# A change to a kernel

A Trainium2 kernel in raw Bass. Each change is traced through the code before it is run; then its result is given, and at the end why.

## The inputs

From the reference program:

~~~python
D_MODEL = 1024
BATCH = 1
SEQ = 128
DEPTH = 2
DEC_BATCH = 1
DEC_SEQ = 256
PAST_LEN = 128
GRID_W = 64
HEAD_DIM = 64
N_HEADS_NA = 8
WIN_ROWS = 8
WIN_COLS = 16
N_HEADS_SWA = 4
N_KV_SWA = 2
SWA_RADIUS = 128
SWA_BLOCK = 128
N_HEADS_RET = 4
RET_CHUNK = 128
CTX_Q_BLOCK = 128
WIDTH_NA = N_HEADS_NA * HEAD_DIM
WIDTH_SWA = N_HEADS_SWA * HEAD_DIM
WIDTH_KV_SWA = N_KV_SWA * HEAD_DIM
WIDTH_RET = N_HEADS_RET * HEAD_DIM
IN_SPLITS = (WIDTH_NA, WIDTH_NA, WIDTH_NA, WIDTH_SWA, WIDTH_KV_SWA, WIDTH_KV_SWA,
             WIDTH_RET, WIDTH_RET, WIDTH_RET, WIDTH_RET, D_MODEL, D_MODEL, D_MODEL)
IN_COLS = sum(IN_SPLITS)
N_GROUPS = 4
EXPERTS_PER_GROUP = 4
N_EXPERTS = N_GROUPS * EXPERTS_PER_GROUP
TOP_K_EXPERT = 2
D_EXPERT = D_MODEL // 4
ROPE_BASE = 10000.0
EPS = 1e-6
kernel_name = "hybrid_dit_natten_swa_retention_hmoe_step"
F32 = jnp.float32
~~~

The reference program's inputs, by name, type and shape:

~~~text
x_prompt: float32 [1, 128, 1024]
x_sample: float32 [1, 256, 1024]
c: float32 [1, 1024]
cache_na_k: float32 [1, 2, 8, 128, 64]
cache_na_v: float32 [1, 2, 8, 128, 64]
cache_swa_k: float32 [1, 2, 2, 128, 64]
cache_swa_v: float32 [1, 2, 2, 128, 64]
state_ret: float32 [1, 2, 2, 4, 64, 64]
c_ctx: float32 [1024]
ada_w: float32 [2, 1024, 6144]
ada_b: float32 [2, 6144]
norm1_g: float32 [2, 1024]
norm2_g: float32 [2, 1024]
w_in: float32 [2, 1024, 6144]
na_rpb: float32 [2, 8, 15, 31]
swa_sink: float32 [2, 4]
ret_decay: float32 [2, 2, 4]
ret_norm_g: float32 [2, 256]
w_br_na: float32 [2, 512, 1024]
w_br_swa: float32 [2, 256, 1024]
w_br_ret: float32 [2, 256, 1024]
w_out: float32 [2, 1024, 1024]
router_group_w: float32 [2, 1024, 4]
router_group_b: float32 [2, 4]
router_expert_w: float32 [2, 1024, 16]
router_expert_b: float32 [2, 16]
w_gate: float32 [2, 16, 1024, 256]
w_up: float32 [2, 16, 1024, 256]
w_down: float32 [2, 16, 256, 1024]
final_norm_g: float32 [1024]
~~~

## The kernel

This version passes the check below. Parts that the changes do not touch are left out, as marked.

~~~python
from contextlib import ExitStack
import numpy as np
import concourse.bass as bass
from concourse import mybir
F32 = mybir.dt.float32
U32 = mybir.dt.uint32
I32 = mybir.dt.int32
ALU = mybir.AluOpType
ACT = mybir.ActivationFunctionType
AX_X = mybir.AxisListType.X
P = 128
D = 1024
DEPTH = 2
TILES = 3
TOK = TILES * P
KT = D // P
GRID_W = 64
HD = 64
HEADS_NA, HEADS_SWA, KV_SWA, HEADS_RET = 8, 4, 2, 4
WIN_COLS, WIN_ROWS = 16, 8
RPB_W = 2 * WIN_COLS - 1
RPB = (2 * WIN_ROWS - 1) * RPB_W
GRID_ROWS = 256 // GRID_W
N_EXP, N_GRP, D_EXP = 16, 4, 256
IN_COLS = 6144
EPS = 1e-6
NEG = -1e30
EXTRA = 5
BLOCKS = N_EXP + EXTRA
QA, KA, VA, QS, KS, VS, QR, KR, VR, GR = 0, 512, 1024, 1536, 1792, 1920, 2048, 2304, 2560, 2816
Z_COLS = 3072
CH = 256
SLOTS = 4
Z_CHUNKS = Z_COLS // CH
G_CHUNKS = (IN_COLS - Z_COLS) // CH
LAYER_CHUNKS = 6 * 4 + Z_CHUNKS + G_CHUNKS + 4 + 4 + 2 * N_EXP + N_EXP
SLOT_LOADS = 16 * LAYER_CHUNKS // SLOTS
BIAS_W = P + 6 * GRID_W + P
C_IDENT, C_COS, C_SIN = 0, 128, 192
C_COLMASK = 256
C_SWAMASK = 320
C_POS = 1088
C_IOTA = 1092
C_TURN = 1108
C_BEFORE = 1236
C_ONE = 1364
C_BLOCK = 1365
C_IOTA5 = 1381
C_END = 1461
C_MASKF, C_MASKB, C_DIFFF, C_DIFFB = 1461, 1589, 1717, 1845
C_ALL = 1973
# ... lines 52 to 86 left out
def build(nc, a, out):
    ctx = ExitStack()
    with ctx:
        def sb(name, shape):
            return ctx.enter_context(nc.sbuf_tensor(name, shape, F32))
        def sem(name):
            return ctx.enter_context(nc.semaphore(name))
# ... lines 94 to 121 left out
        bias = biasT[:, :].rearrange("p (h c) -> p h c", c=BIAS_W)
        oT = biasT[:, 0:KT * TOK].rearrange("p (b n) -> p b n", n=TOK)
        gb = sb("gb", [P, 2, D])
        mrow = sb("mrow", [2, 2 * D])
        work = sb("work", [P, 15 * 256])
        sbuf_s = work[:, 0:3072].rearrange("p (g h c) -> p g h c", g=2, h=4)
        pT = work[:, 3072:3840].rearrange("p (b c) -> p b c", b=2)
# ... lines 129 to 138 left out
        cond = sb("cond", [P, KT, 2])
# ... lines 140 to 168 left out
        nmx = sb("nmx", [P, 2, 4])
        den = sb("den", [P, 2, 4])
        rden = sb("rden", [P, 2, 4])
        sk = sb("sk", [P, 2, 4])
# ... lines 173 to 175 left out
        slot_i = ctx.enter_context(nc.sbuf_tensor("slot_i", [P, 2, TILES], U32))
        extra_i = ctx.enter_context(nc.sbuf_tensor("extra_i", [1, 8], I32))
        fing = biasT[:, 0:D]
        ps = ctx.enter_context(nc.psum_tensor("ps", [P, 8, 512], F32))
        ident = cst[:, C_IDENT:C_IDENT + P]
        init_loaded = sem("init_loaded")
        INIT_LOADS = 7
        SMALL_L = 16 * 27
# ... lines 184 to 189 left out
        adab_loaded = sem("adab_loaded")
        ADA = 12
        ada_row = sem("ada_row")
        mod_psum, MODP = sem("mod_psum"), 2
        mod_ready, MODR = sem("mod_ready"), 4
        gb_psum, GB = sem("gb_psum"), 8
        gb_ready = sem("gb_ready")
        x_ready, XR = sem("x_ready"), 2
        ssq_ready, SSQ = sem("ssq_ready"), 6
        pool_step = sem("pool_step")
        POOL_L = 3
# ... lines 201 to 208 left out
        KV_L = 5 * 16
        rot_act = sem("rot_act")
        rot_dve = sem("rot_dve")
        RD = 6
# ... lines 213 to 217 left out
        BIAS_L = 2 + HEADS_NA
        s_psum, SU = sem("s_psum"), 36
        s_ready = sem("s_ready")
        nmax_ready, NG = sem("nmax_ready"), 9
        exp_ready = sem("exp_ready")
        sink_exp = sem("sink_exp")
        pt_psum = sem("pt_psum")
        pT_ready = sem("pT_ready")
        pv_done = sem("pv_done")
# ... lines 227 to 243 left out
        GT = 24
# ... lines 245 to 278 left out
        DVE_CHAIN = 132
# ... lines 280 to 283 left out
        GROUPS = [(t, kind) for t in range(TILES) for kind in range(3)]
        SCALED = (0, 1, 2, 3, 8, 9, 13, 14)
        POSITION = [0, 2, 1, 3]
        SEG = {}
        n = 0
        for name, count in (("ada0", 8), ("z", Z_CHUNKS), ("g", G_CHUNKS), ("ada2", 4), ("br", 4), ("out", 4),
                            ("ada3", 8), ("ada5", 4), ("moe", 3 * N_EXP)):
            SEG[name] = n
            n += count
        BR_EXTRA = 32
        SLOT_LAYER = SLOT_LOADS + BR_EXTRA
        def moe_seq(u):
            return 0 if u < 0 else 2 + 3 * u
        def moe_down_seq(u):
            return 3 * (u + 1) + 4
        def blocks(l, i, u):
            return l * N_EXP + i * 4 + (u + 1)
        passed = sem("passed")
        def wait_apart(eng, semaphore, value):
            eng.wait_ge(semaphore, value)
            eng.sem_inc(passed, 1)
        INTER = {1: (3, 0), 2: (4, 1)}
# ... lines 306 to 318 left out
            def put(slot, src, l, seq):
                sp.wait_ge(chunk_done, l * LAYER_CHUNKS + (seq + 1))
                sp.dma_start(ring[:, slot] if src.shape[1] == KT else
                             ring[:, slot].rearrange("p k c -> p (k c)").rearrange("p (j n) -> p j n", n=D),
                             src).then_inc(slot_loaded[slot], 16)
            with sp.Fori(0, DEPTH) as l:
                seq = [0]
                def columns(w, first, count, rows="(p k) c -> p k c"):
                    base = seq[0]
                    with sp.Fori(0, count // SLOTS) as i:
                        for s in range(SLOTS):
                            col = sp.snap(i * (SLOTS * CH) + (first + s * CH))
                            kw = {"k": KT} if rows.startswith("(p k)") else {"p": P}
                            src = w[bass.ds(l, 1)].rearrange("a r c -> (a r) c").rearrange(rows, **kw)[:, :, bass.ds(col, CH)]
                            put(s, src, l, i * SLOTS + (base + s))
                    seq[0] += count
# ... lines 335 to 348 left out
                def expert(name, e, slot, i, n):
                    w = a[name].rearrange("l e r c -> (l e) r c")[bass.ds(e, 1)]
                    w = w.rearrange("a (p j) c -> p (a j) c", j=2) if name == "w_down" else \
                        w.rearrange("a (p k) c -> p (a k) c", k=KT)
                    put(slot, w, l, i * 12 + (SEG["moe"] + n))
# ... lines 354 to 356 left out
                def step(i, u):
                    n = moe_seq(u)
                    e = sp.snap(l * N_EXP + i * 4 + (u + 1))
                    expert("w_gate", e, n % SLOTS, i, n)
                    expert("w_up", e, (n + 1) % SLOTS, i, n + 1)
                    before = sp.snap(l * N_EXP + i * 4 + u)
                    expert("w_down", before, (n + 2) % SLOTS, i, n + 2)
# ... lines 364 to 391 left out
        def _(pe):
            def loaded(seg, l, i, s, more=0):
                first = 16 * (SEG[seg] // SLOTS + 1 + more) + (BR_EXTRA if SEG[seg] >= SEG["br"] else 0)
                pe.wait_ge(slot_loaded[s], l * SLOT_LAYER + i * 16 + first)
            def columns_of_mod(l, section, which):
                pe.wait_ge(ada_row, l * ADA + 2 * section + 4 + 1)
                for sec in range(2):
                    for k in range(KT):
                        mm = pe.matmul(ps[:, 4, (sec * KT + k) * 2:(sec * KT + k) * 2 + 2],
                                       mrow[0:2, sec * D + k:(sec + 1) * D:KT], cst[0:2, C_IDENT:C_IDENT + 2],
                                       start=True, stop=True)
                mm.then_inc(mod_psum, 1)
            def broadcast_gate(l, section):
                pe.wait_ge(ada_row, l * ADA + 2 * section + 2 + 1)
                for cnd in range(2):
                    for half in range(2):
                        pe.matmul(ps[:, 4 + 2 * cnd + half, :], cst[0:2, C_IDENT + cnd:C_IDENT + cnd + 1].to_broadcast([2, P]),
                                  mrow[0:2, half * 512:(half + 1) * 512], start=True, stop=True).then_inc(gb_psum, 1)
            def norm_transposes(l, which):
                pe.wait_ge(mod_ready, l * MODR + 2 * which + 2)
                pe.wait_ge(xn_ready, l * XN + 3 * which + 3)
                for k in range(KT):
                    for t in range(TILES):
                        mm = pe.transpose(ps[:, k, t * P:(t + 1) * P], xn[:, t, k:D:KT], ident)
                    mm.then_inc(xT_psum, 1)
                pe.wait_ge(hT_dve, l * HT + 8 * which + 8)
                wait_apart(pe, hT_act, l * HT + 8 * which + 8)
            pe.wait_ge(init_loaded, 16 * INIT_LOADS)
            pe.wait_ge(init_dve, 3)
            with pe.Fori(0, DEPTH) as l:
                def ada_rows(seg, section, count, b0=0):
                    wait_apart(pe, ada_row, l * ADA + 2 * section + 1)
                    with pe.Fori(0, count) as i:
                        pe.wait_ge(ada_row, l * ADA + i * 2 + 2 * section + 1)
                        for s in range(SLOTS):
                            loaded(seg, l, i, s)
                            for k in range(KT):
                                mm = pe.matmul(ps[0:2, b0 + s // 2, (s % 2) * CH:(s % 2 + 1) * CH], cond[:, k, :],
                                               ring[:, s, k, :], start=(k == 0), stop=(k == KT - 1))
                            mm.then_inc(chunk_done, 1)
                pe.wait_ge(x_ready, l * XR + 1)
                ada_rows("ada0", 0, 2)
                columns_of_mod(l, 0, 0)
                norm_transposes(l, 0)
                with pe.Fori(0, Z_CHUNKS // SLOTS) as i:
                    for s in range(SLOTS):
                        loaded("z", l, i, s)
                        b = 3 * (s % 2)
                        if s % 2 == 0:
                            pe.wait_ge(zt_dve, l * ZD + i * 2 + s // 2 + 1)
# ... lines 442 to 482 left out
                def heads_of(g):
                    t, kind = GROUPS[g]
                    for j in range(4):
                        if kind < 2:
                            h = 4 * kind + j
                            hp, qb, kb, cb = HD * (h % 2), h // 2, 4 + h // 2, h // 2
                            v0, vc = VA + h * HD, h
                        else:
                            pos = POSITION[j]
                            hp, qb, kb, cb = HD * (pos % 2), 8 + pos // 2, 10, 4
                            v0, vc = VS + (j // 2) * HD, 8 + j // 2
                        yield t, j, hp, qb, kb, cb, v0, vc
# ... lines 495 to 507 left out
                def prob_transposes(g, j):
                    t = GROUPS[g][0]
                    u = 4 * g + j
                    pe.wait_ge(exp_ready, l * SU + (u + 1))
                    if u >= 2:
                        pe.wait_ge(pT_ready, l * SU + (u - 1))
                    for c in range(1 if t == 0 else 3):
                        mm = pe.transpose(ps[:, 4 + u % 2, c * P:(c + 1) * P], sbuf_s[:, g % 2, j, c * P:(c + 1) * P], ident)
                    mm.then_inc(pt_psum, 1)
# ... lines 517 to 532 left out
                for g in range(NG):
# ... lines 534 to 536 left out
                    for j in range(4):
                        if j < 3:
                            prob_transposes(g, j + 1)
                        values(g, j)
                pe.wait_ge(o_ready, l * NG + NG)
                pe.wait_ge(kd_ready, l * 4 + 4)
                for i, t in enumerate((0, 0, 1, 2)):
# ... lines 544 to 584 left out
                            pe.wait_ge(gate_ready, l * GT + i * 8 + (b + 1))
                            for k in range(KT):
                                mm = pe.matmul(ps[:, b, 0:TOK], ring[:, s, k, j * P:(j + 1) * P], hT[:, k, :],
                                               start=(k == 0), stop=(k == KT - 1))
                            mm.then_inc(gate_psum if j == 0 else chunk_done, 1)
                pe.wait_ge(gate_ready, l * GT + GT + 8)
                ada_rows("ada2", 2, 1)
                broadcast_gate(l, 2)
                for j in range(KT):
                    s = j // 2
                    b = 3 * (j % 2)
                    if j % 2 == 0:
                        first = 16 * (SEG["br"] // SLOTS) + 48
# ... lines 598 to 613 left out
                    for t in range(TILES):
                        for k in range(KT):
                            mm = pe.matmul(ps[:, 3 * (s % 2) + t, 0:CH], zT[:, k, t * P:(t + 1) * P], ring[:, s, k, :],
                                           start=(k == 0), stop=(k == KT - 1))
                    mm.then_inc(chunk_done, 1)
                pe.wait_ge(out_read, l * 4 + 4)
                ada_rows("ada3", 3, 2)
                columns_of_mod(l, 3, 1)
                norm_transposes(l, 1)
                for t in range(TILES):
                    for k in range(KT):
                        mm = pe.matmul(ps[:, 0, t * 20:(t + 1) * 20], hT[:, k, t * P:(t + 1) * P], rw[:, k, :],
                                       start=(k == 0), stop=(k == KT - 1))
                mm.then_inc(lo_psum, 1)
                for t in range(TILES):
# ... lines 629 to 636 left out
                    pe.matmul(ps[:, 0, 64 + 16 * t:80 + 16 * t], cst[:, C_BEFORE:C_BEFORE + P], hotsum[:, t, :],
                              start=(t == 0), stop=True)
                for t in range(TILES):
                    mm = pe.matmul(ps[:, 0, 112:128], ones, hotsum[:, t, :], start=(t == 0), stop=(t == TILES - 1))
                mm.then_inc(rank_psum, 1)
                pe.wait_ge(h2_ready, l * TILES + TILES)
                ada_rows("ada5", 5, 1, 2)
                broadcast_gate(l, 5)
                def inputs_turned(i, u):
                    buf = (u + 1) % 4
                    pe.wait_ge(xg_loaded[buf], l * 64 + i * 16 + 16 * ((u + 1) // 4 + 1))
                    if u >= 0:
                        pe.wait_ge(hg_act, blocks(l, i, u))
                        pe.wait_ge(hg_dve, blocks(l, i, u))
                    for k in range(KT):
                        mm = pe.transpose(ps[:, k // 4, (k % 4) * P:(k % 4 + 1) * P], xg[:, buf, k * P:(k + 1) * P], ident)
                    mm.then_inc(xgT_psum, 1)
# ... lines 654 to 666 left out
                def activations_turned(i, u):
                    pe.wait_ge(a_made, blocks(l, i, u) + 2)
                    for j in range(2):
                        mm = pe.transpose(ps[:, 4, j * P:(j + 1) * P], act_a[:, (u + 1) % 2, j:CH:2], ident)
                    mm.then_inc(aT_psum, 1)
                def down(i, u, last=False):
                    pe.wait_ge(aTs_ready, blocks(l, i, u) + 1)
                    pe.wait_ge(y_act, blocks(l, i, u) + 1)
                    pe.wait_ge(y_dve, blocks(l, i, u) + 1)
                    n = 11 if last else moe_down_seq(u)
                    loaded("moe", l, i * 3, n % SLOTS, n // SLOTS)
                    w = ring[:, n % SLOTS].rearrange("p k c -> p (k c)").rearrange("p (j n) -> p j n", n=D)
                    for half in range(2):
                        for j in range(2):
                            mm = pe.matmul(ps[:, 5 + half, :], aTs[:, (u + 1) % 2, j, :], w[:, j, half * 512:(half + 1) * 512],
                                           start=(j == 0), stop=(j == 1))
                        mm.then_inc(y_psum if half == 0 else chunk_done, 1)
                pe.wait_ge(ada_row, l * ADA + ADA + 1)
                pe.wait_ge(gb_ready, l * GB + GB)
                inputs_turned(0, -1)
# ... lines 687 to 735 left out
        def _(dve):
            count = [0]
            def link(ins):
                count[0] += 1
                ins.then_inc(dve_chain, 1)
            def linked(l):
                dve.wait_ge(dve_chain, l * DVE_CHAIN + count[0])
            def bcast(ap, shape, axis):
                return ap.unsqueeze(axis).to_broadcast(shape)
# ... lines 745 to 752 left out
            dve.wait_ge(init_dve, 2)
            dve.tensor_scalar(cond[:, :, :], cond[:, :, :], 0.5, None, ALU.mult).then_inc(init_dve, 1)
            dve.wait_ge(act_init, 3)
            dve.scalar_tensor_tensor(out=lg[:, :], in0=lgt[:, 0, :], scalar=0.0, in1=lgt[:, 3, :],
# ... lines 757 to 774 left out
            dve.tensor_tensor(decv, decv, back, ALU.add).then_inc(init_dve, 1)
            dve.wait_ge(init_dve, 14)
            with dve.Fori(0, DEPTH) as l:
                def done(seg, n):
                    dve.wait_ge(chunk_done, l * LAYER_CHUNKS + (SEG[seg] + SLOTS) + n)
                def ada_rows(seg, which, count, b0=0):
                    wait_apart(dve, adab_loaded, l * 64 + 16 * (which + 1))
                    with dve.Fori(0, count) as i:
                        for b in range(2):
                            done(seg, i * SLOTS + 2 * (b + 1))
                            row = mrow[0:2, bass.ds(i * D + b * 512, 512)]
                            dve.tensor_tensor(row, row, ps[0:2, b0 + b, :], ALU.add).then_inc(ada_row, 1)
                def modulation_columns(which):
                    dve.wait_ge(mod_psum, l * MODP + which + 1)
                    dve.wait_ge(gains_loaded, l * 32 + 32)
                    v = ps[:, 4, 0:32].rearrange("p (s k c) -> p s k c", s=2, c=2)
                    dve.tensor_copy(shift[:, :, :], v[:, 0]).then_inc(mod_ready, 1)
                    dve.scalar_tensor_tensor(out=scale[:, :, :], in0=v[:, 1], scalar=1.0,
                                             in1=bcast(gain[:, which, :], [P, KT, 2], 2),
                                             op0=ALU.add, op1=ALU.mult).then_inc(mod_ready, 1)
                def norm(which):
                    dve.wait_ge(rstd_ready, l * RS + which + 1)
                    for t in range(TILES):
                        dve.tensor_scalar(xn[:, t, :], x[:, t, :], rstd[:, t:t + 1], None, ALU.mult).then_inc(xn_ready, 1)
                    dve.wait_ge(mod_ready, l * MODR + 2 * which + 2)
                    for k in range(0, KT, 2):
                        dve.wait_ge(xT_psum, l * XT + 8 * which + k + 1)
                        for c, (n0, n1) in enumerate(((0, P), (P, TOK))):
                            dve.tensor_scalar(hT[:, k, n0:n1], ps[:, k, n0:n1], scale[:, k, c:c + 1], shift[:, k, c:c + 1],
                                              ALU.mult, ALU.add).then_inc(hT_dve, 1)
                ada_rows("ada0", 0, 2)
                modulation_columns(0)
                norm(0)
                with dve.Fori(0, Z_CHUNKS // SLOTS) as i:
                    for s in (0, 2):
                        done("z", i * SLOTS + (s + 1))
                        dve.tensor_copy(zt[:, :, bass.ds(i * (SLOTS * CH) + s * CH, CH)],
                                        ps[:, 0:3, 0:CH]).then_inc(zt_dve, 1)
                for h in range(HEADS_NA):
                    dve.wait_ge(bias_psum, l * HEADS_NA + h + 1)
# ... lines 815 to 843 left out
                def maxima(g):
                    t, kind = GROUPS[g]
                    if g >= 2:
                        dve.wait_ge(pt_psum, l * SU + 4 * (g - 1))
                    for j in range(4):
                        wait_apart(dve, s_psum, l * SU + 4 * g + j + 1)
                        w = P if t == 0 else 384
                        h = 4 * kind + j if kind < 2 else 0
# ... lines 852 to 855 left out
                        dve.tensor_tensor_reduce(sbuf_s[:, g % 2, j, 0:w], ps[:, (4 * g + j) % 4, 0:w], add, 1.0, NEG,
                                                 ALU.add, ALU.max, mx[:, g % 2, j:j + 1]).then_inc(s_ready, 1)
                    dve.wait_ge(s_ready, l * SU + 4 * g + 4)
                    if kind == 2:
                        link(dve.tensor_tensor(mx[:, g % 2, :], mx[:, g % 2, :], sink[:, :], ALU.max))
                        linked(l)
                        link(dve.tensor_scalar(nmx[:, g % 2, :], mx[:, g % 2, :], -1.0, None, ALU.mult))
                        linked(l)
                        dve.tensor_tensor(sk[:, g % 2, :], sink[:, :], nmx[:, g % 2, :], ALU.add).then_inc(nmax_ready, 1)
                    else:
                        dve.tensor_scalar(nmx[:, g % 2, :], mx[:, g % 2, :], -1.0, None, ALU.mult).then_inc(nmax_ready, 1)
# ... lines 867 to 885 left out
                def diagonal(bank, i, par):
                    v = ps[par * HD:(par + 1) * HD, bank, :].rearrange("p (i b e) -> p i b e", i=2, b=2)
                    return v[:, i, :, par * HD:(par + 1) * HD]
# ... lines 889 to 902 left out
                def by_parity(ap, n):
                    return ap.rearrange("p (b r n) -> p r b n", b=2, n=n)
# ... lines 905 to 914 left out
                def head_view(ap):
                    return ap.rearrange("p (h d) -> p h d", d=HD)
# ... lines 917 to 976 left out
                for s in range(4):
# ... lines 978 to 985 left out
                    dve.wait_ge(out_read, l * 4 + s + 1)
                    ins = dve.tensor_tensor(x[:, :, cols], x[:, :, cols], tmp, ALU.add)
                    if s < 3:
                        link(ins)
                    else:
                        ins.then_inc(x_ready, 1)
                ada_rows("ada3", 2, 2)
                modulation_columns(1)
                linked(l)
                dve.wait_ge(x_ready, l * XR + 1 + 1)
                norm(1)
                iota16 = cst[:, C_IOTA:C_IOTA + 16]
                iota4 = cst[:, C_IOTA:C_IOTA + 4]
                def one_hot(values, n, iota, maximum, tmp, idx, out_hot):
                    link(dve.tensor_reduce(maximum, values, AX_X, ALU.max))
                    linked(l)
                    link(dve.tensor_tensor(tmp, values, bcast(maximum, [P, TILES, n], 2), ALU.is_equal))
                    linked(l)
                    link(dve.scalar_tensor_tensor(out=tmp, in0=tmp, scalar=-99.0, in1=bcast(iota, [P, TILES, n], 1),
                                                  op0=ALU.mult, op1=ALU.add))
                    linked(l)
                    link(dve.tensor_reduce(idx, tmp, AX_X, ALU.min))
                    linked(l)
                    link(dve.tensor_tensor(out_hot, tmp, bcast(idx, [P, TILES, n], 2), ALU.is_equal))
                    linked(l)
# ... lines 1011 to 1090 left out
                def inputs_copied(i, u):
                    dve.wait_ge(xgT_psum, blocks(l, i, u) + 1)
                    dve.tensor_copy(hgT[:, (u + 1) % 2, 4:8, :].rearrange("p k n -> p (k n)"), ps[:, 1, :]).then_inc(hg_dve, 1)
                def activated(i, u):
                    par = (u + 1) % 2
                    dve.wait_ge(th_ready, blocks(l, i, u) + 1)
                    dve.scalar_tensor_tensor(out=act_t[:, par], in0=act_t[:, par], scalar=1.0, in1=ps[:, 2 + par, 0:CH],
                                             op0=ALU.add, op1=ALU.mult).then_inc(e_mul, 1)
                    dve.wait_ge(e_mul, blocks(l, i, u) + 1)
                    done("moe", i * 12 + moe_seq(u) + 2)
                    dve.tensor_tensor(act_a[:, par], act_t[:, par], ps[:, 2 + par, CH:2 * CH], ALU.mult).then_inc(a_made, 1)
                def activations_copied(i, u):
                    dve.wait_ge(aT_psum, blocks(l, i, u) + 1)
                    dve.tensor_copy(aTs[:, (u + 1) % 2].rearrange("p j n -> p (j n)"), ps[:, 4, 0:CH]).then_inc(aTs_ready, 1)
                def output_copied(i, u, last=False):
                    buf = (u + 1) % 4
                    done("moe", i * 12 + (11 if last else moe_down_seq(u)) + 1)
                    dve.wait_ge(y_free, blocks(l, i, u) + 1)
                    dve.tensor_copy(yb[:, buf, 512:D], ps[:, 6, :]).then_inc(y_dve, 1)
                inputs_copied(0, -1)
                activated(0, -1)
                inputs_copied(0, 0)
                with dve.Fori(0, 3) as i:
                    for u in range(4):
                        activated(i, u)
                        activations_copied(i, u - 1)
                        inputs_copied(i, u + 1)
                        output_copied(i, u - 1)
                for u in range(3):
                    activated(3, u)
                    activations_copied(3, u - 1)
                    if u < 2:
                        inputs_copied(3, u + 1)
                    output_copied(3, u - 1)
                activations_copied(3, 2)
                output_copied(3, 2, last=True)
                wait_apart(dve, routed, l + 1)
                extra = dve.value_load(extra_i[0:1, 0:1], min_val=0, max_val=EXTRA)
                with dve.If(extra > 0):
                    wait_apart(dve, y_free, l * N_EXP + N_EXP + 4)
                    with dve.Fori(0, EXTRA) as n:
# ... lines 1132 to 1136 left out
                        dve.wait_ge(ov_m, l * EXTRA + n + 1)
                        dve.tensor_tensor(act_a[:, 0], act_t[:, 0], ps[:, 2, CH:2 * CH], ALU.mult).then_inc(ov_a, 1)
                        dve.wait_ge(ov_aT, l * EXTRA + n + 1)
                        dve.tensor_copy(aTs[:, 0].rearrange("p j n -> p (j n)"), ps[:, 4, 0:CH]).then_inc(ov_as, 1)
                        dve.wait_ge(ov_y, l * EXTRA + n + 1)
                        dve.tensor_copy(yb[:, 0].rearrange("p (h c) -> p h c", h=2), ps[:, 5:7, :]).then_inc(ov_ye, 1)
# ... lines 1143 to 1147 left out
                for t in range(TILES):
# ... lines 1149 to 1158 left out
                    else:
                        ins.then_inc(x_ready, 1)
                linked(l)
                dve.wait_ge(x_ready, l * XR + XR + 1)
                assert count[0] == DVE_CHAIN, count[0]
            dve.wait_ge(rstd_ready, DEPTH * RS + 1)
# ... lines 1165 to 1169 left out
        def _(act):
            act.wait_ge(init_loaded, 16 * INIT_LOADS)
            act.activation(condt[:, :, :], condr[:, :, :], ACT.Tanh, scale=0.5).then_inc(act_init, 1)
            act.wait_ge(init_dve, 1)
            act.activation(lgt[:, 2, :], lgt[:, 1, :], ACT.Exp, scale=-1.0).then_inc(act_init, 1)
            act.wait_ge(act_init, 2)
            act.activation(lgt[:, 3, :], lgt[:, 2, :], ACT.Ln, bias=1.0).then_inc(act_init, 1)
            act.wait_ge(init_dve, 10)
            act.activation(qdec[:, :, :, :], qdec[:, :, :, :], ACT.Exp).then_inc(act_init, 1)
            act.activation(kdec[:, :, :, :], kdec[:, :, :, :], ACT.Exp).then_inc(act_init, 1)
            act.activation(cdec[:, :, :, :], cdl[:, :, :, :], ACT.Exp).then_inc(act_init, 1)
# ... lines 1181 to 1188 left out
            def squares(ready):
                act.wait_ge(*ready)
                for t in range(TILES):
                    act.activation(xn[:, t, :], x[:, t, :], ACT.Square, accum_out=ssq[:, t:t + 1]).then_inc(ssq_ready, 1)
            with act.Fori(0, DEPTH) as l:
                def done(seg, n):
                    act.wait_ge(chunk_done, l * LAYER_CHUNKS + (SEG[seg] + SLOTS) + n)
# ... lines 1196 to 1215 left out
                for rp in range(2):
                    for h in range(HEADS_NA):
# ... lines 1218 to 1220 left out
                        act.dma_start(bias_turned[rp * GRID_W:(rp + 1) * GRID_W, h, :].rearrange("p (s c) -> p s c", s=6),
                                      src).then_inc(small_loaded, 16)
                def norm(which):
                    act.wait_ge(mod_ready, l * MODR + 2 * which + 2)
                    for k in range(1, KT, 2):
                        act.wait_ge(xT_psum, l * XT + 8 * which + k + 1)
                        for c, (n0, n1) in enumerate(((0, P), (P, TOK))):
                            act.activation(hT[:, k, n0:n1], ps[:, k, n0:n1], ACT.Identity, scale=scale[:, k, c:c + 1],
                                           bias=shift[:, k, c:c + 1]).then_inc(hT_act, 1)
                def gate_rows(which, factor):
                    for n in range(4):
                        act.wait_ge(gb_psum, l * GB + 4 * which + n + 1 + 1)
                        act.activation(gb[:, n // 2, (n % 2) * 512:(n % 2 + 1) * 512], ps[:, 4 + n, :], ACT.Copy,
                                       scale=factor).then_inc(gb_ready, 1)
                squares((x_ready, l * XR + 1))
                norm(0)
                with act.Fori(0, Z_CHUNKS // SLOTS) as i:
                    for s in (1, 3):
                        done("z", i * SLOTS + (s + 1))
                        act.activation(zt[:, :, bass.ds(i * (SLOTS * CH) + s * CH, CH)], ps[:, 3:6, 0:CH],
                                       ACT.Copy).then_inc(zt_act, 1)
                act.wait_ge(bias_psum, l * HEADS_NA + HEADS_NA)
                act.wait_ge(zt_dve, l * ZD + ZD + 1)
                act.wait_ge(zt_act, l * ZD + ZD + 1)
                act.activation(rot[:, 0, 0:256].rearrange("p (ha hb i) -> p hb ha i", ha=2, hb=2),
                               zt[:, 0, QS:QS + 256].rearrange("p (hb ha i) -> p hb ha i", ha=2, hb=2), ACT.Copy).then_inc(rot_act, 1)
                act.activation(rot[:, 0, 256:384], zt[:, 0, KS:KS + P], ACT.Copy).then_inc(rot_act, 1)
                for u in range(1, TP, 2):
                    act.wait_ge(t_psum, l * TP + u + 1)
                    if u == 9:
                        act.activation(kcT[:, 4, :], ps[:, 1, 0:P], ACT.Copy).then_inc(t_act, 1)
                        continue
                    v = u if u < 8 else u - 2
                    act.activation(qkT[:, v, :], ps[:, u % 8, 0:TOK], ACT.Copy,
                                   scale=HD ** -0.5 if v in SCALED else 1.0).then_inc(t_act, 1)
                act.activation(tgr, zt[:, :, GR:GR + 256], ACT.Tanh, scale=0.5).then_inc(tgr_ready, 1)
                def exps(g):
                    t, kind = GROUPS[g]
                    w = P if t == 0 else 384
                    act.wait_ge(nmax_ready, l * NG + g + 1)
                    for j in range(4):
                        act.activation(sbuf_s[:, g % 2, j, 0:w], sbuf_s[:, g % 2, j, 0:w], ACT.Exp,
                                       bias=nmx[:, g % 2, j:j + 1], accum_out=den[:, g % 2, j:j + 1]).then_inc(exp_ready, 1)
                    if kind == 2:
                        act.activation(sk[:, g % 2, :], sk[:, g % 2, :], ACT.Exp).then_inc(sink_exp, 1)
                def copies(g):
                    t = GROUPS[g][0]
                    w = P if t == 0 else 384
                    for j in range(4):
                        u = 4 * g + j
                        act.wait_ge(pt_psum, l * SU + u + 1)
                        if u >= 2:
                            act.wait_ge(pv_done, l * SU + u - 1)
                        act.activation(pT[:, u % 2, 0:w], ps[:, 4 + u % 2, 0:w], ACT.Copy).then_inc(pT_ready, 1)
                exps(0)
                for g in range(NG):
                    if g + 1 < NG:
                        exps(g + 1)
                    copies(g)
                for j in range(1, KT, 2):
                    act.wait_ge(ot_psum, l * KT + j + 1)
                    act.activation(oT[:, j, :], ps[:, j, 0:TOK], ACT.Copy).then_inc(ot_act, 1)
                with act.Fori(0, G_CHUNKS // SLOTS) as i:
                    for b in range(8):
                        if b % 2 == 0:
# ... lines 1286 to 1293 left out
                for t in range(TILES):
                    act.wait_ge(h2_psum, l * TILES + t + 1)
                    act.activation(xn[:, t, :].rearrange("p (h c) -> p h c", h=2), ps[:, 2 + 2 * t:4 + 2 * t, :],
                                   ACT.Copy).then_inc(h2_ready, 1)
                act.wait_ge(router_sub, l * 2 + 1)
                act.activation(r4[:, 2], r4[:, 2], ACT.Exp).then_inc(router_exp, 1)
                act.wait_ge(router_sub, l * 2 + 2)
                act.activation(r1[:, 4, :], r1[:, 4, :], ACT.Exp).then_inc(router_exp, 1)
                gate_rows(1, 1.0)
                def inputs_copied(i, u):
                    act.wait_ge(xgT_psum, blocks(l, i, u) + 1)
                    act.activation(hgT[:, (u + 1) % 2, 0:4, :].rearrange("p k n -> p (k n)"), ps[:, 0, :],
                                   ACT.Copy).then_inc(hg_act, 1)
                def gate_tanh(i, u):
                    par = (u + 1) % 2
                    if u >= 0:
                        act.wait_ge(a_made, blocks(l, i, u))
                    done("moe", i * 12 + moe_seq(u) + 2)
                    act.activation(act_t[:, par], ps[:, 2 + par, 0:CH], ACT.Tanh, scale=0.5).then_inc(th_ready, 1)
                def output_copied(i, u):
                    buf = (u + 1) % 4
                    act.wait_ge(y_psum, blocks(l, i, u) + 1)
                    act.wait_ge(y_free, blocks(l, i, u) + 1)
                    act.activation(yb[:, buf, 0:512], ps[:, 5, :], ACT.Copy).then_inc(y_act, 1)
                inputs_copied(0, -1)
                gate_tanh(0, -1)
# ... lines 1320 to 1353 left out
            def root(n, ready, src, mid, dst, width, mean, signal):
                wait_apart(pool, *ready)
                pool.tensor_scalar(mid[:, :], src[:, :], 1.0 / mean, EPS, ALU.mult, ALU.add).then_inc(pool_step, 1)
                pool.wait_ge(pool_step, n)
                pool.tensor_tensor(dst[:, :], mid[:, :], mhalf[:, 0:width], ALU.pow).then_inc(signal, 1)
# ... lines 1359 to 1362 left out
                def ada_bias(first, count, ready):
                    pool.wait_ge(*ready)
                    pool.dma_start(mrow[0:2, 0:count], a["ada_b"][bass.ds(l, 1), first:first + count].to_broadcast([2, count])
                                   ).then_inc(adab_loaded, 16)
# ... lines 1367 to 1402 left out
                def load_block(row, buf):
                    pool.dma_start(xg[:, buf, :], a["xs"][bass.ds(row, P)]).then_inc(xg_loaded[buf], 16)
                def store_block(i, u):
                    buf = (u + 1) % 4
                    row = pool.snap(i * (4 * P) + (u + 1) * P)
                    pool.wait_ge(y_act, blocks(l, i, u) + 2)
                    pool.wait_ge(y_dve, blocks(l, i, u) + 2)
                    pool.dma_start(a["ys"][bass.ds(row, P)], yb[:, buf, :]).then_inc(y_stored, 16)
# ... lines 1411 to 1440 left out
_OUTS = {"y_prompt": (1, 128, 1024), "y_sample": (1, 256, 1024), "new_na_k": (1, 2, 8, 128, 64),
         "new_na_v": (1, 2, 8, 128, 64), "new_swa_k": (1, 2, 2, 128, 64), "new_swa_v": (1, 2, 2, 128, 64),
         "new_state": (1, 2, 2, 4, 64, 64)}
def kernel(**inputs):
# ... lines 1445 to 1452 left out
    for name, v in laid.items():
        arrays[f"in_{name}"] = v
        args[name] = nc.dram_tensor(f"in_{name}", v.shape, mybir.dt.from_np(v.dtype), kind="ExternalInput").ap()
    for name, shape in _OUTS.items():
        outs[name] = nc.dram_tensor(f"out_{name}", shape, F32, kind="ExternalOutput").ap()
    for name in ("xs", "ys"):
        args[name] = nc.dram_tensor(f"scratch_{name}", (BLOCKS * P, D), F32, kind="Internal").ap()
# ... lines 1460 to 1463 left out
~~~

## The check

Each version is built for the chip and then run in the instruction-level simulator with its race detector on. The run must end, and the outputs must be finite and agree with the reference within bounds. A version can fail by a data race, a semaphore race, a deadlock, NaN or inf, wrong values, a read of memory that it has not written, or a refusal by the build. The simulator fills memory that was never written with NaN and refuses most reads of bytes that still belong to an earlier tile.

## Change 1, to the kernel above

~~~diff
--- before.py
+++ after.py
@@ -397,7 +397,7 @@
                 pe.wait_ge(ada_row, l * ADA + 2 * section + 4 + 1)
                 for sec in range(2):
                     for k in range(KT):
-                        mm = pe.matmul(ps[:, 4, (sec * KT + k) * 2:(sec * KT + k) * 2 + 2],
+                        mm = pe.matmul(ps[:, 7, (sec * KT + k) * 2:(sec * KT + k) * 2 + 2],
                                        mrow[0:2, sec * D + k:(sec + 1) * D:KT], cst[0:2, C_IDENT:C_IDENT + 2],
                                        start=True, stop=True)
                 mm.then_inc(mod_psum, 1)
@@ -407,10 +407,13 @@
                     for half in range(2):
                         pe.matmul(ps[:, 4 + 2 * cnd + half, :], cst[0:2, C_IDENT + cnd:C_IDENT + cnd + 1].to_broadcast([2, P]),
                                   mrow[0:2, half * 512:(half + 1) * 512], start=True, stop=True).then_inc(gb_psum, 1)
-            def norm_transposes(l, which):
-                pe.wait_ge(mod_ready, l * MODR + 2 * which + 2)
+            def norm_transposes(l, section, which):
                 pe.wait_ge(xn_ready, l * XN + 3 * which + 3)
+                pe.wait_ge(ada_row, l * ADA + 2 * section + 4 + 1)
                 for k in range(KT):
+                    if k == KT - 1:
+                        columns_of_mod(l, section, which)
+                        pe.wait_ge(mod_ready, l * MODR + 2 * which + 2)
                     for t in range(TILES):
                         mm = pe.transpose(ps[:, k, t * P:(t + 1) * P], xn[:, t, k:D:KT], ident)
                     mm.then_inc(xT_psum, 1)
@@ -419,20 +422,16 @@
             pe.wait_ge(init_loaded, 16 * INIT_LOADS)
             pe.wait_ge(init_dve, 3)
             with pe.Fori(0, DEPTH) as l:
-                def ada_rows(seg, section, count, b0=0):
-                    wait_apart(pe, ada_row, l * ADA + 2 * section + 1)
-                    with pe.Fori(0, count) as i:
-                        pe.wait_ge(ada_row, l * ADA + i * 2 + 2 * section + 1)
+                def ada_rows(seg, count, b0=0):
+                    for i in range(count):
                         for s in range(SLOTS):
                             loaded(seg, l, i, s)
                             for k in range(KT):
-                                mm = pe.matmul(ps[0:2, b0 + s // 2, (s % 2) * CH:(s % 2 + 1) * CH], cond[:, k, :],
+                                mm = pe.matmul(ps[0:2, b0 + 2 * i + s // 2, (s % 2) * CH:(s % 2 + 1) * CH], cond[:, k, :],
                                                ring[:, s, k, :], start=(k == 0), stop=(k == KT - 1))
                             mm.then_inc(chunk_done, 1)
-                pe.wait_ge(x_ready, l * XR + 1)
-                ada_rows("ada0", 0, 2)
-                columns_of_mod(l, 0, 0)
-                norm_transposes(l, 0)
+                ada_rows("ada0", 2)
+                norm_transposes(l, 0, 0)
                 with pe.Fori(0, Z_CHUNKS // SLOTS) as i:
                     for s in range(SLOTS):
                         loaded("z", l, i, s)
@@ -588,7 +587,7 @@
                                                start=(k == 0), stop=(k == KT - 1))
                             mm.then_inc(gate_psum if j == 0 else chunk_done, 1)
                 pe.wait_ge(gate_ready, l * GT + GT + 8)
-                ada_rows("ada2", 2, 1)
+                ada_rows("ada2", 1)
                 broadcast_gate(l, 2)
                 for j in range(KT):
                     s = j // 2
@@ -617,9 +616,8 @@
                                            start=(k == 0), stop=(k == KT - 1))
                     mm.then_inc(chunk_done, 1)
                 pe.wait_ge(out_read, l * 4 + 4)
-                ada_rows("ada3", 3, 2)
-                columns_of_mod(l, 3, 1)
-                norm_transposes(l, 1)
+                ada_rows("ada3", 2)
+                norm_transposes(l, 3, 1)
                 for t in range(TILES):
                     for k in range(KT):
                         mm = pe.matmul(ps[:, 0, t * 20:(t + 1) * 20], hT[:, k, t * P:(t + 1) * P], rw[:, k, :],
@@ -640,7 +638,7 @@
                     mm = pe.matmul(ps[:, 0, 112:128], ones, hotsum[:, t, :], start=(t == 0), stop=(t == TILES - 1))
                 mm.then_inc(rank_psum, 1)
                 pe.wait_ge(h2_ready, l * TILES + TILES)
-                ada_rows("ada5", 5, 1, 2)
+                ada_rows("ada5", 1, 2)
                 broadcast_gate(l, 5)
                 def inputs_turned(i, u):
                     buf = (u + 1) % 4
@@ -778,16 +776,15 @@
                 def done(seg, n):
                     dve.wait_ge(chunk_done, l * LAYER_CHUNKS + (SEG[seg] + SLOTS) + n)
                 def ada_rows(seg, which, count, b0=0):
-                    wait_apart(dve, adab_loaded, l * 64 + 16 * (which + 1))
-                    with dve.Fori(0, count) as i:
-                        for b in range(2):
-                            done(seg, i * SLOTS + 2 * (b + 1))
-                            row = mrow[0:2, bass.ds(i * D + b * 512, 512)]
-                            dve.tensor_tensor(row, row, ps[0:2, b0 + b, :], ALU.add).then_inc(ada_row, 1)
+                    dve.wait_ge(adab_loaded, l * 64 + 16 * (which + 1))
+                    for n in range(2 * count):
+                        done(seg, 2 * (n + 1))
+                        row = mrow[0:2, n * 512:(n + 1) * 512]
+                        dve.tensor_tensor(row, row, ps[0:2, b0 + n, :], ALU.add).then_inc(ada_row, 1)
                 def modulation_columns(which):
                     dve.wait_ge(mod_psum, l * MODP + which + 1)
                     dve.wait_ge(gains_loaded, l * 32 + 32)
-                    v = ps[:, 4, 0:32].rearrange("p (s k c) -> p s k c", s=2, c=2)
+                    v = ps[:, 7, 0:32].rearrange("p (s k c) -> p s k c", s=2, c=2)
                     dve.tensor_copy(shift[:, :, :], v[:, 0]).then_inc(mod_ready, 1)
                     dve.scalar_tensor_tensor(out=scale[:, :, :], in0=v[:, 1], scalar=1.0,
                                              in1=bcast(gain[:, which, :], [P, KT, 2], 2),
@@ -796,14 +793,14 @@
                     dve.wait_ge(rstd_ready, l * RS + which + 1)
                     for t in range(TILES):
                         dve.tensor_scalar(xn[:, t, :], x[:, t, :], rstd[:, t:t + 1], None, ALU.mult).then_inc(xn_ready, 1)
+                    ada_rows("ada3" if which else "ada0", 2 * which, 2)
+                    modulation_columns(which)
                     dve.wait_ge(mod_ready, l * MODR + 2 * which + 2)
                     for k in range(0, KT, 2):
                         dve.wait_ge(xT_psum, l * XT + 8 * which + k + 1)
                         for c, (n0, n1) in enumerate(((0, P), (P, TOK))):
                             dve.tensor_scalar(hT[:, k, n0:n1], ps[:, k, n0:n1], scale[:, k, c:c + 1], shift[:, k, c:c + 1],
                                               ALU.mult, ALU.add).then_inc(hT_dve, 1)
-                ada_rows("ada0", 0, 2)
-                modulation_columns(0)
                 norm(0)
                 with dve.Fori(0, Z_CHUNKS // SLOTS) as i:
                     for s in (0, 2):
@@ -989,10 +986,8 @@
                         link(ins)
                     else:
                         ins.then_inc(x_ready, 1)
-                ada_rows("ada3", 2, 2)
-                modulation_columns(1)
-                linked(l)
-                dve.wait_ge(x_ready, l * XR + 1 + 1)
+                linked(l)
+                wait_apart(dve, x_ready, l * XR + 1 + 1)
                 norm(1)
                 iota16 = cst[:, C_IOTA:C_IOTA + 16]
                 iota4 = cst[:, C_IOTA:C_IOTA + 4]
@@ -1112,13 +1107,13 @@
                 inputs_copied(0, 0)
                 with dve.Fori(0, 3) as i:
                     for u in range(4):
+                        activations_copied(i, u - 1)
                         activated(i, u)
-                        activations_copied(i, u - 1)
                         inputs_copied(i, u + 1)
                         output_copied(i, u - 1)
                 for u in range(3):
+                    activations_copied(3, u - 1)
                     activated(3, u)
-                    activations_copied(3, u - 1)
                     if u < 2:
                         inputs_copied(3, u + 1)
                     output_copied(3, u - 1)
@@ -1254,29 +1249,32 @@
                     act.activation(qkT[:, v, :], ps[:, u % 8, 0:TOK], ACT.Copy,
                                    scale=HD ** -0.5 if v in SCALED else 1.0).then_inc(t_act, 1)
                 act.activation(tgr, zt[:, :, GR:GR + 256], ACT.Tanh, scale=0.5).then_inc(tgr_ready, 1)
-                def exps(g):
+                def exp(g, j):
                     t, kind = GROUPS[g]
                     w = P if t == 0 else 384
-                    act.wait_ge(nmax_ready, l * NG + g + 1)
+                    if j == 0:
+                        act.wait_ge(nmax_ready, l * NG + g + 1)
+                    act.activation(sbuf_s[:, g % 2, j, 0:w], sbuf_s[:, g % 2, j, 0:w], ACT.Exp,
+                                   bias=nmx[:, g % 2, j:j + 1], accum_out=den[:, g % 2, j:j + 1]).then_inc(exp_ready, 1)
+                    if kind == 2 and j == 3:
+                        act.activation(sk[:, g % 2, :], sk[:, g % 2, :], ACT.Exp).then_inc(sink_exp, 1)
+                def copy(g, j):
+                    w = P if GROUPS[g][0] == 0 else 384
+                    u = 4 * g + j
+                    act.wait_ge(pt_psum, l * SU + u + 1)
+                    if u >= 2:
+                        act.wait_ge(pv_done, l * SU + u - 1)
+                    act.activation(pT[:, u % 2, 0:w], ps[:, 4 + u % 2, 0:w], ACT.Copy).then_inc(pT_ready, 1)
+                for j in range(4):
+                    exp(0, j)
+                for g in range(NG):
+                    copy(g, 0)
+                    copy(g, 1)
                     for j in range(4):
-                        act.activation(sbuf_s[:, g % 2, j, 0:w], sbuf_s[:, g % 2, j, 0:w], ACT.Exp,
-                                       bias=nmx[:, g % 2, j:j + 1], accum_out=den[:, g % 2, j:j + 1]).then_inc(exp_ready, 1)
-                    if kind == 2:
-                        act.activation(sk[:, g % 2, :], sk[:, g % 2, :], ACT.Exp).then_inc(sink_exp, 1)
-                def copies(g):
-                    t = GROUPS[g][0]
-                    w = P if t == 0 else 384
-                    for j in range(4):
-                        u = 4 * g + j
-                        act.wait_ge(pt_psum, l * SU + u + 1)
-                        if u >= 2:
-                            act.wait_ge(pv_done, l * SU + u - 1)
-                        act.activation(pT[:, u % 2, 0:w], ps[:, 4 + u % 2, 0:w], ACT.Copy).then_inc(pT_ready, 1)
-                exps(0)
-                for g in range(NG):
-                    if g + 1 < NG:
-                        exps(g + 1)
-                    copies(g)
+                        if g + 1 < NG:
+                            exp(g + 1, j)
+                        if j < 2:
+                            copy(g, j + 2)
                 for j in range(1, KT, 2):
                     act.wait_ge(ot_psum, l * KT + j + 1)
                     act.activation(oT[:, j, :], ps[:, j, 0:TOK], ACT.Copy).then_inc(ot_act, 1)
~~~

### Trace

1. Hunks in order.
   - `columns_of_mod`: output bank 4 becomes bank 7, columns 0..31.
   - `norm_transposes`: takes `section`; waits `xn_ready` and `ada_row`; the columns and the `mod_ready` wait move to k = 7.
   - PE `ada_rows`: unrolled; the `ada_row` waits and the `x_ready` wait go; banks are `b0 + 2*i + s//2`. Four call sites change.
   - DVE `ada_rows`: unrolled, `wait_apart` becomes `wait_ge`, banks are `b0 + n`. `modulation_columns` reads bank 7.
   - DVE `norm`: `xn` is written before the rows and columns. Both callers change.
   - MoE on DVE: `activations_copied(u-1)` now precedes `activated(u)`.
   - ACT: `exps`/`copies` are split into `exp`/`copy` and interleaved.

2. Row arithmetic. With count 2, i = 0 fills banks 0 and 1 and i = 1 fills banks 2 and 3, each from two 256-column chunks. DVE n = 0 waits `done(seg, 2)` and reads bank 0; n = 3 waits `done(seg, 8)` and reads bank 3. `mrow` ranges 0:512 to 1536:2048 match its 2048 columns. Each DVE read meets a bank that PE has left, so the dropped per-trip `ada_row` wait is replaced by distinct banks. The second chunk's `start=True` in a bank clears bits, not data, and the first chunk's group has finished; the Trainium skill's PSUM page states this. "ada5" with `b0=2` stays in banks 2 and 3, as before.

3. Counts. Sections give 4, 2, 4, 2 increments of `ada_row`, which is ADA = 12, over an initial 1. Section 0 needs `l*12+5`, section 3 needs `l*12+6+5 = 11`; both mean all four adds are complete. `2 * which` gives bias loads 0 and 2, so the waits are 16 and 48 as before. `loaded` with an integer `i` gives `l*SLOT_LAYER + 16*i + first`, the same value as the loop register gave.

4. Do the row matmuls overwrite a bank still being read, now that PE does not wait?
   - Layer 0: nothing printed used PSUM earlier; `cond` is covered by `init_dve` 3.
   - Layer 1, banks 2 and 3: `activations_turned` waits `a_made` at `blocks + 2`, that is 17 for the last block of layer 0. `a_made` follows the tanh read through `th_ready` and both DVE reads. Banks 0 and 1 are evacuated into `hgT`, which gate_up consumes; its waits are left out, as is most of the extra path.
   - ada2: `gate_ready` at `l*GT+GT+8` drains the gates first.
   - ada3: `out_read, l*4+4` frees banks 0..5, including the newly used 2 and 3.
   - ada5: `h2_ready` frees banks 2 and 3.
   The printed part closes.

5. Bank 7 at k = 7. PE writes 32 columns, increments `mod_psum`, waits for both `mod_ready` increments, then transposes into the same bank. Both DVE reads of bank 7 carry those increments, so no transpose meets them. Earlier readers: `gate_rows` reads bank 7; for section 5 PE itself waits `gb_ready, l*GB+GB`, and for section 2 the x update that gives `xn_ready` uses `gb`. Values and h2 uses lie before those.

6. Banks 0..6 for k = 0..6. They are written after `ada_row` is complete, so DVE has read banks 0..3. For banks 4, 5 and 6 the `xn_ready` wait comes after `rstd_ready`, which follows the ACT squares after `x_ready`; for norm 0 in layer 1 that lies behind the expert output copies. Closed.

7. Is there a ring DVE–PE? DVE writes `xn`, then needs `chunk_done` from the rows, which PE issues before waiting for `xn_ready`. PE then needs `ada_row`, which DVE gives. DVE next needs `mod_psum`, which PE reaches after transposes with no other DVE demand. PE waits `mod_ready`, which DVE supplies before its `xT_psum` waits. ACT waits `mod_ready` too. No ring.
   A new dependence exists: `mod_psum` now follows `xn_ready` and so Pool's `root`. If Pool waited for `mod_psum` before that root, for the next bias, it would hang. Pool's order there is left out, so no finding rests on it.

8. Data of the moved `norm`. `xn` is written after `rstd_ready`, and the squares wrote `xn` earlier, so no order was lost. For norm 1, `linked(l)` and `wait_apart(dve, x_ready, l*XR+2)` precede the reads of `x`. The number of `link` calls is unchanged, so DVE_CHAIN holds. `shift` and `scale` are rewritten only after `mod_psum`, which lies behind the `hT_act` and `hT_dve` waits of the previous norm. The next bias load into `mrow` has its ready condition left out; `mod_psum` still comes with the last column matmul.

9. `adab_loaded` by a plain wait: DVE then waits `chunk_done` in a separate `wait_ge` before the add. Consecutive waits stand elsewhere, and the loop boundary that separated them is gone. Each increment comes from Pool's one sequence of loads. Nothing shown makes a second increment able to meet this wait.

10. MoE order. At i = 0, u = 0 DVE now waits for `aT_psum` of block -1 first. PE's transposes need `a_made` of block -1, given by the prologue's `activated(0, -1)`. Middle trip u = 2: transposes of block 1 need `a_made` of block 1, given in trip u = 1; `inputs_copied(2)` was done then too, and `output_copied(0)` as well, which frees `y_dve` for down. Last: `activations_copied(3, 1)`, then `activated(3, 2)`, then the tail. No printed PE wait before `activations_turned(u-1)` needs `a_made` of u. `aTs` and bank 4 stay guarded by `aT_psum` and `aTs_ready`. The full PE sequence is left out, but the printed dependencies run one way.

11. ACT interleave. g = 0: exps 0..3, then `copy(0,0)` and `copy(0,1)` need transposes 1 and 2, both with exps available. `exp(1,0)` waits `nmax_ready` 2; group 1's maxima need scores, which in the old order had to come before any copy of group 0. `copy(0,2)` has u = 2 and waits `pv_done` 1, which needs only `copy(0,0)`. Group 4: `copy(4,0)` has u = 16, `pv_done` 15; `copy(4,1)` waits `pv_done` 16, the end of group 3, all of whose copies are issued. Maxima of group 5 wait `pt_psum` 16, also independent of ACT's blocked position. Last g = 8: only copies 0..3. Totals stay 36 for `exp_ready` and `pT_ready`, 4 per group in order, and `sink_exp` follows j = 3.

12. Buffers there: `exp(g+1, j)` uses the `(g+1) % 2` half of `sbuf_s`, `nmx`, `den`, while transposes of g read the other. The wait at j = 0 covers j = 1..3 on ACT's in-order queue. The reuse of `den` rests on DVE's normalise order, left out and not altered.

13. Weighing: no fault follows from the printed lines. The riskiest new access is the column write and transpose in bank 7, closed by `pe.wait_ge(mod_ready, l * MODR + 2 * which + 2)` at k = 7. The residual risk is a hang through Pool's unseen order of bias load and root. The forecast is a pass.

Verdict before the run: it passes the check (chance of passing: 79 in 100).

### Result

The version passed the check.

## Why change 1 passed

A near version deadlocked:

~~~text
DeadlockException: Deadlock detected!
simulate(): machine quiescent with 5 timeline(s) still parked — deadlock:
  Core 0: DVE waits for PE, PE waits for DVE.
  The program has branches, so an instruction said to be still to come may never run.
  Core 0: DVE is stuck at I-5676 (FusedRegOps, just before kernel.py:788): mod_psum (Sem112) is 0 and must be >= 1. PE I-961 (Matmult, kernel.py:400) would add 1, but comes 37 instructions after I-5650, where PE is stuck; 1 more instruction would add to it.
[cut]
~~~

From that version to this one:

~~~diff
--- before.py
+++ after.py
@@ -794,4 +794,6 @@
                     for t in range(TILES):
                         dve.tensor_scalar(xn[:, t, :], x[:, t, :], rstd[:, t:t + 1], None, ALU.mult).then_inc(xn_ready, 1)
+                    ada_rows("ada3" if which else "ada0", 2 * which, 2)
+                    modulation_columns(which)
                     dve.wait_ge(mod_ready, l * MODR + 2 * which + 2)
                     for k in range(0, KT, 2):
@@ -800,6 +802,4 @@
                             dve.tensor_scalar(hT[:, k, n0:n1], ps[:, k, n0:n1], scale[:, k, c:c + 1], shift[:, k, c:c + 1],
                                               ALU.mult, ALU.add).then_inc(hT_dve, 1)
-                ada_rows("ada0", 0, 2)
-                modulation_columns(0)
                 norm(0)
                 with dve.Fori(0, Z_CHUNKS // SLOTS) as i:
@@ -987,8 +987,6 @@
                     else:
                         ins.then_inc(x_ready, 1)
-                ada_rows("ada3", 2, 2)
-                modulation_columns(1)
-                linked(l)
-                dve.wait_ge(x_ready, l * XR + 1 + 1)
+                linked(l)
+                wait_apart(dve, x_ready, l * XR + 1 + 1)
                 norm(1)
                 iota16 = cst[:, C_IOTA:C_IOTA + 16]
~~~

The rule comes from the code and is confirmed by the message: each engine waits in program order, so whatever lets PE reach the column matmuls must be issued by DVE before it waits for them.

The change moved `columns_of_mod` to k = 7, behind `pe.wait_ge(xn_ready, l * XN + 3 * which + 3)` and 7 × 3 = 21 transposes. `mod_psum` therefore now depends on `xn`. What keeps this right is that `norm` first issues the `dve.tensor_scalar(xn[:, t, :], ...).then_inc(xn_ready, 1)` loop, and only then `ada_rows` and `modulation_columns(which)`.

The near version called `ada_rows("ada0", 0, 2)` and `modulation_columns(0)` before `norm(0)`. DVE stood in `modulation_columns` with mod_psum 0, needing 1, and had not written `xn`. The message does not name PE's wait at I-5650. It is likely `xn_ready`, because DVE had already passed its `ada_row` adds. The distance fits: 21 transposes plus 16 column matmuls are the 37 instructions up to I-961.

The same order stood before `norm(1)`; that second hang is not run. There `linked(l)` and the `x_ready` wait stand ahead of `norm(1)`, which reads `x`, in both versions; the repair also makes that wait a `wait_apart`.

On a chip. No chip run of this version is shown, and a pass in the simulator leaves that open.

The trace in hindsight. The forecast was right. Step 7 decided it: it walked `xn`, `chunk_done`, `ada_row`, `mod_psum` and `mod_ready` in order and found no ring. Step 13 names bank 7 as the riskiest access, while the near version broke on the order step 7 had checked.



Step 4 (gate_up and the extra path), step 5 (the use of `gb` in the `x` update), step 7 (Pool's order), step 8 (when `mrow` is reloaded), step 10 (PE's full sequence) and step 12 (normalise) rested partly on left-out lines. Step 9 rested on a guess about consecutive waits. For the checker, the pass settles Pool's order, the plain `adab_loaded` wait and the reuse of the banks.

To carry over. When a producer on one engine is moved behind a wait on a second engine, check that the second engine issues what satisfies that wait before its own wait on the moved producer, at every call site.
